# A change to a kernel

A Trainium2 kernel in raw Bass. Each change is traced through the code before it is run; then its result is given, and at the end why.

## The inputs

From the reference program:

~~~python
D_MODEL = 1024
BATCH = 1
SEQ = 512
DEPTH = 2
D_MIX = D_MODEL
DN_HEADS = 4
DN_DK = 128
DN_DV = 128
DN_CONV = 4
DN_CHUNK = 64
DN_WIDTH = DN_HEADS * DN_DV
DN_KEY_WIDTH = DN_HEADS * DN_DK
GLA_HEADS = 4
GLA_DK = 64
GLA_DV = 128
GLA_GATE_RANK = 16
GLA_TAU = 16.0
GLA_CHUNK = 16
GLA_WIDTH = GLA_HEADS * GLA_DV
GLA_KEY_WIDTH = GLA_HEADS * GLA_DK
IN_SIZES = (DN_KEY_WIDTH, DN_KEY_WIDTH, DN_WIDTH,
            DN_WIDTH,
            DN_HEADS, DN_HEADS,
            GLA_KEY_WIDTH, GLA_KEY_WIDTH, GLA_WIDTH,
            GLA_WIDTH,
            GLA_GATE_RANK)
D_IN_PROJ = 3 * 512 + 512 + 4 + 4 + 256 + 256 + 512 + 512 + 16
DEEPNORM_ALPHA = (2.0 * DEPTH) ** 0.25
DEEPNORM_BETA = (8.0 * DEPTH) ** -0.25
NORM_EPS = 1e-6
N_MIXERS = 3
BLOCK = 128
EPS = 1e-6
NEG = -1e30
SB_HEADS = 16
SB_HEAD_DIM = 64
DIL_GROUPS = ((128, 1), (512, 4), (2048, 16))
DIL_HEADS = 8
DIL_HEAD_DIM = 64
N_BUCKETS = 32
BUCKET_MAX_DIST = 2048
MLA_HEADS = 16
MLA_Q_RANK = 384
def setup_inputs(seed=0):
    out = dict(first_inputs(seed))
    for name, value in second_inputs(seed + 1).items():
        if name != "x":
            out[name + "_2"] = value
    return out
def setup_inputs(seed=0):
    import zlib
    import numpy as np
    out = dict(_drawn_inputs(seed))
    spreads = {}
    factors = {'gla_gate_b': 3.691, 'dn_norm_g': 7.785, 'gla_norm_g': 8.0}
    for name, (base, spread) in spreads.items():
        noise = np.random.default_rng([zlib.crc32(name.encode()), seed]).standard_normal(out[name].shape)
        drawn = base * np.exp(spread * noise) if base else spread * noise
        out[name] = __import__('jax').numpy.asarray(drawn.astype(out[name].dtype))
    for name, factor in factors.items():
        out[name] = (out[name] * factor).astype(out[name].dtype)
    return out
~~~

## The kernel

This version passes the check below. Parts that the changes do not touch are left out, as marked.

~~~python
import math
from collections import Counter, namedtuple
from contextlib import ExitStack, contextmanager
import numpy as np
import concourse.bass as bass
from concourse import mybir
F32 = mybir.dt.float32
F32R = mybir.dt.float32r
I32 = mybir.dt.int32
ALU = mybir.AluOpType
ACT = mybir.ActivationFunctionType
AX_X = mybir.AxisListType.X
P = 128
# ... lines 14 to 16 left out
TT = T // P
LAYERS = 2
CHUNK = 2048
NORM_EPS = 1e-6
HEADS = 4
# ... lines 22 to 30 left out
DIL_HEADS = 8
DIL_GROUPS = 3
DIL_RATES = (1, 4, 16)
ORDER = (1, 4, 4)
# ... lines 35 to 62 left out
LEVELS = (1, 2, 4, 8, 16, 32, 64)
# ... lines 64 to 71 left out
H_RESET = H_LEVEL + 2 * P * len(LEVELS)
# ... lines 73 to 79 left out
def constants():
# ... lines 81 to 94 left out
    for n, s in enumerate(LEVELS):
# ... lines 96 to 152 left out
class Stream:
    def __init__(self, k, weights, base, chunks, cols, pieces, inputs, source, ahead, ready=0):
# ... lines 155 to 158 left out
        self.weights, self.base, self.chunks, self.cols = weights, base, chunks, cols
# ... lines 160 to 163 left out
    def load(self, sp, s, between=None):
        def body(i):
            for u in range(2):
# ... lines 167 to 171 left out
                sp.dma_start(self.raw[:, u, 0:self.cols], self.weights[self.base + c]).then_inc(self.landed[u], 16)
# ... lines 173 to 180 left out
        if self.ahead is not None:
            weights, index, cols = self.ahead
            for u in range(2):
                sp.wait_ge(s.split, self.chunks - 1 + u - self.ready)
                sp.dma_start(self.raw[:, u, 0:cols], weights[index + u]).then_inc(self.next_landed[u], 16)
# ... lines 186 to 188 left out
    def high(self, act, s, c, u):
# ... lines 190 to 192 left out
        act.copy(self.whi[:, u, 0:self.cols], self.raw[:, u, 0:self.cols]).then_inc(s.high, 1)
# ... lines 194 to 198 left out
    def low(self, dve, s, c, u):
        dve.wait_ge(s.high, c + 1 - self.ready)
        dve.tensor_tensor(self.wlo[:, u, 0:self.cols], self.raw[:, u, 0:self.cols],
                          self.whi[:, u, 0:self.cols].bitcast(F32), ALU.subtract).then_inc(s.split, 1)
# ... lines 203 to 244 left out
            pe.matmul(out, a[0], w[0][:, b], start=k == 0, stop=False)
            pe.matmul(out, a[1], w[0][:, b], start=False, stop=False)
            mm = pe.matmul(out, a[0], w[1][:, b], start=False, stop=k == KD - 1)
        return mm
    def token_block(self, pe, out, u, t, b, k):
        w = [x[:, u, b * T:(b + 1) * T] for x in (self.whi, self.wlo)]
        a = [x[:, k, t * P:(t + 1) * P] for x in (self.ahi, self.alo)]
        pe.matmul(out, a[0], w[0], start=k == 0, stop=False)
        pe.matmul(out, a[1], w[0], start=False, stop=False)
        return pe.matmul(out, a[0], w[1], start=False, stop=k == KD - 1)
    def wake(self, pe):
        for _ in range(WAKE):
            pe.matmul(self.k.ps[:, 6], self.k.x[:, 0, 0:P], self.k.x[:, 1], start=True, stop=True)
    def products(self, pe, s, i, ps, freed=None, per_tile=1):
        for u in range(2):
            pe.wait_ge(s.split, 2 * i + u + 1)
            for n in range(2):
                tile = 4 * i + 2 * u + n
                if not (static(i) and i == 0):
                    pe.wait_ge(freed or s.freed, per_tile * (tile - 3))
                out = ps[:, 2 * u + n]
                self.feature_tile(pe, out, u, KD * n, KD, 0, True, True,
                                  s.in_lo if static(i) and tile == 0 else None).then_inc(s.made, 1)
    def token_products(self, pe, s, i, ps, tokens=None):
        for u in range(2):
            pe.wait_ge(s.split, 2 * i + u + 1)
            for t in range(TT):
                if u == 0:
                    pe.wait_ge(s.freed, 4 * i + t - 3)
                mm = self.token_tile(pe, ps[:, t], u, t, tokens)
                if u == 1:
                    mm.then_inc(s.made, 1)
GEMM = ("split", "in_hi", "in_lo", "high", "made", "freed")
@contextmanager
def operands(nc, k, inputs):
    with ExitStack() as stack:
        k.ahi = stack.enter_context(sbuf(nc, "inputs_high", [P, inputs, T], F32R))
        k.alo = stack.enter_context(sbuf(nc, "inputs_low", [P, inputs, T], F32R))
        yield
        k.landed, k.next_landed = k.next_landed, k.landed
def hybrid_projections(nc, k, layer, h, gla):
    ps, par, con, x = k.ps, h.par, k.con, k.x
    ident, ones, eps = con[:, K_IDENT:K_IDENT + P], con[:, K_ONES:K_ONES + P], con[:, K_EPS:K_EPS + 1]
    reset = k.hcon[:, H_RESET:H_RESET + T]
    taps = par[:, C_TAP:C_TAP + 4 * QKV].rearrange("p (w c a) -> p w c a", w=4, a=1)
    n_levels = len(LEVELS)
    n_pairs = TT * (n_levels + 1)
# ... lines 292 to 298 stand in the diff
        y = stack.enter_context(sbuf(nc, "conv", [P, 4, T], F32))
        sq = stack.enter_context(sbuf(nc, "squares", [P, 4, T], F32))
        inv = stack.enter_context(sbuf(nc, "inverse_norm", [P, 4, T], F32))
        small = stack.enter_context(sbuf(nc, "gate_rank_and_logits", [P, T], F32))
        gt = stack.enter_context(sbuf(nc, "gate_steps", [P, 8, 16], F32))
        ba = h.ba[:].rearrange("p (t c) -> p t c", t=TT)
        def b16(n):
            return gt[:, n].rearrange("p (t h) -> p t h", t=TT)
# ... lines 307 to 312 stand in the diff
        bsum = lx
        q, kk = h.gqk[:, 0:2], h.gqk[:, 2:4]
        cq = [v.rearrange("p f (t i) -> p (f t) i", i=P) for v in (bsum, kend)]
        def lower(v, n):
            return v.rearrange("p h (b i) -> p (h b) i", i=2 * LEVELS[n])[:, :, 0:LEVELS[n]]
# ... lines 318 to 324 stand in the diff
            return [j for j in range(n_pairs) if 2 + pair_place(j) // (2 * KD) == c]
        with nc.Block() as block:
            def park(sp):
                sp.wait_ge(s.new_x, KD)
                sp.dma_start(k.x_parked, x[:]).then_inc(s.parked, 16)
            @block.sync
            def _(sp):
                if layer == 0:
                    for u in range(2):
                        sp.wait_ge(k.x_landed[u], 16)
                    sp.dma_start(k.x_parked, x[:]).then_inc(s.parked, 16)
                    st.load(sp, s)
                    sp.wait_ge(k.late, 80)
                else:
                    st.load(sp, s, lambda: park(sp))
            @block.tensor
            def _(pe):
# ... lines 342 to 367 stand in the diff
                    if j >= 4:
                        pe.wait_ge(s.inv_ln, j - 3)
                    elif j == 0:
                        pe.wait_ge(s.taken, n_pairs)
                        pe.wait_ge(s.turned_read, 2)
                        pe.wait_ge(s.gcol, 1)
                    pe.matmul(ps[:, 4 + j % 4], ones, sq[:, j % 4], start=True, stop=True).then_inc(s.square_sum, 1)
                def beside(c, b):
                    if 2 <= c < first_conv:
                        for j in pairs_of(c):
                            if pair_place(j) == 2 * KD * (c - 2) + b:
                                pair(j)
                    elif c == 7 and b == 8:
                        pe.wait_ge(s.k_end, 1)
                        pe.wait_ge(s.taken, n_pairs)
                        for f in range(2):
                            for t in range(TT):
                                mm = pe.transpose(ps[:, 4 + f, t * P:(t + 1) * P], kend[:, f, t * P:(t + 1) * P], ident)
                            mm.then_inc(s.turned, 1)
                    elif c == 8 and b == 8:
                        pe.wait_ge(s.g_ready, 1)
                        pe.matmul(ps[:, 6, 0:16], k.hcon[:, H_INCL:H_INCL + P], h.g[:].rearrange("p t h -> p (t h)"),
                                  start=True, stop=True).then_inc(s.gcol_sum, 1)
                    elif c in (9, 10) and b in (5, 13):
                        sum_squares(2 * (c - 9) + b // 8)
                    elif c == 12 and b in (3, 6, 9, 12):
                        sum_squares(3 + b // 3)
                def small_rows(tiles):
                    for j in tiles:
                        if layer == 0 and j % (KD // 2) == 0:
                            pe.wait_ge(k.x_landed[j // (KD // 2)], 16)
                        part = slice(ROW_TILE * (j % ROW_TILES), ROW_TILE * (j % ROW_TILES + 1))
                        mm = pe.matmul(ps[part, 4], par[:, C_SMALL + j * N_SMALL:C_SMALL + (j + 1) * N_SMALL],
                                       x[:, j], start=j < ROW_TILES, stop=j >= KD - ROW_TILES)
                        if j == KD - 1:
                            mm.then_inc(s.small, 1)
                def logits():
                    pe.wait_ge(s.small_out, 1)
                    for f in range(2):
                        mm = pe.matmul(ps[:, 6 + f], h.w2[:, f * P:(f + 1) * P], small[:], start=True, stop=True)
                    mm.then_inc(s.logits, 1)
                if layer == 0:
                    pe.wait_ge(k.first_params, 32)
                    small_rows(range(KD))
                behind = 3
                for step in range(KD + behind):
                    if step < KD:
# ... lines 415 to 460 left out
            def _(act):
                def falls(n):
                    act.wait_ge(s.apart, 2 * n + 2)
                    act.activation(fall[:, n % 2], fall[:, n % 2], ACT.Exp, scale=1.0 / GLA_TAU).then_inc(s.falls, 1)
# ... lines 465 to 549 left out
                for slot in range(2):
                    act.copy(ks[:, slot], kk).then_inc(s.slot_filled, 1)
                    if layer:
                        falls(slot)
                        if slot == 0:
                            st.high(act, s, 3, 1)
                if layer == 0:
                    falls(0)
                    falls(1)
                    st.high(act, s, 3, 1)
                falls(2)
                gla_v(0)
                st.high(act, s, 4, 0)
                gla_v(1)
                gla_v(2)
                falls(3)
                gla_v(3)
                act.wait_ge(s.parked, 16)
                act.wait_ge(s.in_lo, KD)
                for c in range(4, first_conv):
                    st.high(act, s, c + 1, (c + 1) % 2)
                    if c == 5:
                        falls(5)
                    elif c == 6:
                        act.activation(gla.q_sum[:], bsum, ACT.Exp, scale=1.0 / GLA_TAU).then_inc(s.end_exp, 1)
                        act.wait_ge(s.end_arg, 1)
                        act.activation(kend, kend, ACT.Exp, scale=1.0 / GLA_TAU).then_inc(s.end_exp, 1)
                        act.activation(gla.f_last[:], cq[0][:, :, P - 1].rearrange("p (f t) -> p f t", f=2), ACT.Exp,
                                       scale=1.0 / GLA_TAU).then_inc(s.end_exp, 1)
                    gate(2 * c)
                    if c == 5:
                        falls(6)
                    if c == 4:
                        falls(4)
                        act.wait_ge(s.small_out, 2)
                        act.activation(b16(0), ba[:, :, 0:HEADS], ACT.Exp, scale=-1.0).then_inc(s.gate_act, 1)
                        act.activation(gt[:, 7, 0:HEADS], par[:, C_ALOG:C_ALOG + HEADS], ACT.Exp).then_inc(s.gate_act, 1)
                    gate(2 * c + 1)
                    if c == 4:
                        act.wait_ge(s.gate_dve, 1)
                        act.activation(b16(2), b16(1), ACT.Abs).then_inc(s.gate_act, 1)
                    if c == 5:
                        act.wait_ge(s.gate_act, 3)
                        act.activation(b16(3), b16(2), ACT.Exp, scale=-1.0).then_inc(s.gate_act, 1)
                        act.wait_ge(s.gate_act, 4)
                        act.activation(b16(4), b16(3), ACT.Ln, bias=con[:, K_ONE:K_ONE + 1]).then_inc(s.gate_act, 1)
                for c in range(first_conv, end_conv):
# ... lines 597 to 603 stand in the diff
                            act.wait_ge(s.turned, f + 1)
                            act.copy(gla.k_end[:, :, f], ps[:, 4 + f].rearrange("p (t d) -> p t d", t=TT)) \
                                .then_inc(s.turned_read, 1)
                    if c == 12:
                        inverse(4)
                        inverse(5)
                    tap(tile)
                    if c == 12:
                        inverse(6)
                        inverse(7)
                    tap(tile + 1)
                    if c < 11:
                        for n in range(2):
                            silu(tile + n)
                            if c < 10:
                                act.wait_ge(s.freed, tile + n + 9)
                                act.activation(x[:, tile + n], x[:, tile + n], ACT.Silu).then_inc(s.z_silu, 1)
                        for n in range(2):
                            square(tile + n)
                    elif c == 11:
                        exp_and_log(act)
                        for j in range(4):
                            inverse(j)
                for tile in range(8, QKV):
                    silu(tile)
                last_gate(6)
                last_gate(7)
            @block.vector
            def _(dve):
                def take(j):
                    n, t = j // TT, j % TT
                    dve.wait_ge(s.pair, j + 1)
                    b = pair_bank(j)
                    if n:
# ... lines 638 to 644 stand in the diff
                        dve.wait_ge(s.filled, 1)
                        dst = gla.scores[:, t].rearrange("p (y f) i -> p y f i", y=2)
                        src = ps[:, b:b + 2, 0:2 * P].rearrange("p y (f i) -> p y f i", f=2)
                        mask = ident.bitcast(I32).unsqueeze(1).unsqueeze(1).to_broadcast([P, 2, 2, P])
                    dve.copy_predicated(dst, mask, src).then_inc(s.taken, 1)
                def apart(n):
                    size = LEVELS[n]
                    low, up = (part(bsum, n) for part in (lower, upper))
# ... lines 653 to 659 stand in the diff
                    dve.wait_ge(s.tap, tile + 1)
                    for back in (1, 2, 3):
                        if back > 1:
                            dve.wait_ge(s.conv, 3 * tile + back - 1)
                        dve.scalar_tensor_tensor(y[:, tile % 4, back:], ps[:, (2 * first_conv + tile) % 4, 0:T - back], taps[:, 3 - back, tile],
                                                 y[:, tile % 4, back:], ALU.mult, ALU.add).then_inc(s.conv, 1)
                def normed(j):
                    dve.wait_ge(s.inv_norm, j + 1)
                    dve.tensor_tensor(h.qkv[:, j], h.qkv[:, j], inv[:, j % 4], ALU.mult).then_inc(s.normed, 1)
                if layer == 0:
                    dve.memset(gla.scores[:], 0.0).then_inc(s.filled, 1)
                    st.low(dve, s, 0, 0)
                    st.input_low(dve, s, 0, KD // 2)
                    st.low(dve, s, 1, 1)
                    st.input_low(dve, s, KD // 2, KD)
                    dve.wait_ge(k.late, 80)
                else:
                    for j in range(KD):
                        if j >= 3:
                            dve.wait_ge(s.left_over, j - 2)
                        dve.tensor_tensor(x[:, j], x[:, j], k.norm[:, 1], ALU.mult).then_inc(s.scaled_x, 1)
                        if j + 3 < KD:
                            dve.tensor_tensor(x[:, j + 3], x[:, j + 3], k.norm[:, 0], ALU.subtract).then_inc(s.left_over, 1)
                        if j >= 1:
                            dve.wait_ge(s.new_x, j)
                            st.input_low(dve, s, j - 1, j)
                        if j == 2:
                            st.low(dve, s, 1, 1)
                    dve.wait_ge(s.new_x, KD)
                    st.input_low(dve, s, KD - 1, KD)
                    dve.memset(gla.scores[:], 0.0).then_inc(s.filled, 1)
                dve.wait_ge(s.act_step, 5)
                dve.scalar_tensor_tensor(lx, lx, 0.0, la, ALU.min, ALU.subtract).then_inc(s.log_f, 1)
                dve.wait_ge(s.log_f, 1)
                for f in range(2):
                    dve.tensor_tensor_scan(bsum[:, f], reset, lx[:, f], 0.0, ALU.mult, ALU.add).then_inc(s.sums, 1)
                if layer:
                    st.low(dve, s, 2, 0)
                dve.wait_ge(s.sums, 2)
                apart(0)
                apart(1)
                if layer == 0:
                    st.low(dve, s, 2, 0)
                for c in range(2, first_conv):
                    if c != 3:
                        st.low(dve, s, c + 1, (c + 1) % 2)
                    if c == 4:
                        dve.wait_ge(s.small_out, 2)
                        dtb = par[:, C_DTB:C_DTB + HEADS].unsqueeze(1).to_broadcast([P, TT, HEADS])
                        dve.tensor_tensor(b16(1), ba[:, :, HEADS:], dtb, ALU.add).then_inc(s.gate_dve, 1)
                    elif c == 6:
                        dve.wait_ge(s.gate_act, 1)
                        dve.tensor_scalar(b16(5), b16(0), 1.0, None, ALU.add).then_inc(s.gate_dve, 1)
                        dve.wait_ge(s.gate_dve, 2)
                        dve.reciprocal(h.beta[:], b16(5)).then_inc(s.gate_dve, 1)
                        dve.wait_ge(s.gate_act, 5)
                        dve.scalar_tensor_tensor(b16(6), b16(1), 0.0, b16(4), ALU.max, ALU.add).then_inc(s.gate_dve, 1)
                        dve.wait_ge(s.gate_dve, 4)
                        rate = gt[:, 7, 0:HEADS].unsqueeze(1).to_broadcast([P, TT, HEADS])
                        dve.scalar_tensor_tensor(h.g[:], b16(6), -1.0, rate, ALU.mult, ALU.mult).then_inc(s.g_ready, 1)
                    for j in pairs_of(c):
                        take(j)
                        if j == 7:
                            st.low(dve, s, 4, 0)
# ... lines 724 to 730 stand in the diff
                            dve.wait_ge(s.end_exp, 2)
                            dve.tensor_tensor(kend, kend, kk, ALU.mult).then_inc(s.k_end, 1)
                dve.tensor_tensor(gla.q_sum[:], gla.q_sum[:], q, ALU.mult).then_inc(s.end_arg, 1)
                for c in range(first_conv, end_conv):
                    tile = 2 * (c - first_conv)
                    st.low(dve, s, c + 1, (c + 1) % 2)
                    if c == 12:
                        normed(4)
                        normed(5)
                    conv(tile)
                    if c == 12:
                        normed(6)
                        normed(7)
                    conv(tile + 1)
                    if c == 8:
                        dve.wait_ge(s.gcol_sum, 1)
                        dve.tensor_copy(h.gcol[:], ps[:, 6, 0:16].rearrange("p (t h) -> p t h", t=TT)).then_inc(s.gcol, 1)
                    if c == 11:
                        for j in range(4):
# ... lines 750 to 755 stand in the diff
                    if n < 2:
# ... lines 757 to 766 stand in the diff
    ps, par, con = k.ps, h.par, k.con
    ident, incl = con[:, K_IDENT:K_IDENT + P], k.hcon[:, H_INCL:H_INCL + P]
    q, kk, v = h.qkv[:, 0:4], h.qkv[:, 4:8], h.qkv[:, 8:12]
    with ExitStack() as stack, phase(
            nc, "row", "row_exp", "diff", "row_read", "decay", "masked", "kb", "scaled", "turned", "turned_read",
            "last_arg", "last_exp", "pair", "pair_read", "coupled") as s:
        def sb(name, shape):
            return stack.enter_context(sbuf(nc, name, shape, F32))
        beta, g, gcol = h.beta, h.g, h.gcol
        erow, kb = [k.raw[:, u].rearrange("p (h i) -> p h i", h=HEADS) for u in range(2)]
        decay = a.inv_t
        coupling = v.rearrange("p t (h i) -> p t h i", h=HEADS)
        last = sb("to_last", [P, 2, HEADS, TT])
        with nc.Block() as block:
            @block.scalar
            def _(act):
                def turned(n):
                    hd = n % HEADS
                    act.wait_ge(s.turned, n + 1)
                    for t in range(TT):
                        col = beta[:, t, hd:hd + 1] if n < HEADS else last[:, 1, hd, t:t + 1]
                        dst = a.vb if n < HEADS else a.kdec
                        ins = act.activation(dst[:, t, hd], ps[:, 6 + n % 2, t * P:(t + 1) * P], ACT.Copy, scale=col)
                    ins.then_inc(s.turned_read, 1)
                exp_and_log(act)
                for n in range(HEADS + 1):
                    if n < HEADS:
                        act.wait_ge(s.row, 2 * n + 1)
                        act.activation(erow[:, n], ps[:, (2 * n) % 4], ACT.Exp).then_inc(s.row_exp, 1)
                    if n >= 1:
                        act.wait_ge(s.diff, 4 * n)
                        act.activation(decay[:, :, n - 1], decay[:, :, n - 1], ACT.Exp).then_inc(s.decay, 1)
                    if n < HEADS:
                        turned(n)
                act.wait_ge(s.last_arg, HEADS)
                act.activation(last[:, 1], last[:, 0], ACT.Exp).then_inc(s.last_exp, 1)
                act.wait_ge(s.last_exp, 1)
                for n in range(HEADS, 2 * HEADS):
                    turned(n)
            @block.vector
            def _(dve):
                for n in range(HEADS):
                    row = ps[:, (2 * n) % 4].rearrange("p (t i) -> p t i", t=TT)
                    dve.wait_ge(s.row_exp, n + 1)
                    for t in range(TT):
                        dve.tensor_scalar(decay[:, t, n], row[:, t], gcol[:, t, n:n + 1], 0.0,
                                          ALU.subtract, ALU.min).then_inc(s.diff, 1)
# ... lines 814 to 817 left out
                    dve.tensor_tensor(a.kbg[:, n], kb[:, n], erow[:, n], ALU.mult).then_inc(s.scaled, 1)
                for n in range(2 * TT):
                    t = n % TT
                    dve.wait_ge(s.pair, n + 1)
# ... lines 822 to 826 left out
            def _(pool):
# ... lines 828 to 831 left out
                for n in range(HEADS):
                    pool.wait_ge(s.row_exp, n + 1)
                    pool.tensor_tensor(a.qg[:, n], q[:, n], erow[:, n], ALU.mult).then_inc(s.scaled, 1)
                    pool.tensor_copy(a.elast[:, n], erow[:, n].rearrange("p (t i) -> p t i", t=TT)[:, :, P - 1]) \
                        .then_inc(s.scaled, 1)
# ... lines 837 to 842 left out
            def _(pe):
# ... lines 844 to 852 left out
                def turn(n):
                    src = v if n < HEADS else kk
                    if n >= 2:
                        pe.wait_ge(s.turned_read, n - 1)
                    for t in range(TT):
                        mm = pe.transpose(ps[:, 6 + n % 2, t * P:(t + 1) * P],
                                          src[:, n % HEADS, t * P:(t + 1) * P], ident)
# ... lines 860 to 873 left out
                for n in range(2 * TT):
                    cols = slice((n % TT) * P, (n % TT + 1) * P)
                    if n >= 2:
                        pe.wait_ge(s.pair_read, n - 1)
                    for hd in range(HEADS):
                        mm = pe.matmul(ps[:, n % 2, hd * P:(hd + 1) * P], kk[:, hd, cols],
                                       (kb if n < TT else q)[:, hd, cols], start=True, stop=True)
                    mm.then_inc(s.pair, 1)
                    if n in (1, 3):
                        turn(HEADS + 2 + n // 2)
def solve(nc, k, layer, h, a):
    ps, con = k.ps, k.con
    ident = con[:, K_IDENT:K_IDENT + P]
    n_levels = len(LEVELS)
    last = n_levels - 1
    mid = last - 1
    half, quarter = P // 2, P // 4
    first_step, steps, behind = TT, TT * n_levels, 2
    with ExitStack() as stack, phase(
# ... lines 893 to 897 left out
        def lower(v, n):
            return v.rearrange("p h (b i) -> p (h b) i", i=2 * LEVELS[n])[:, :, 0:LEVELS[n]]
        def upper(v, n):
            return v.rearrange("p h (b i) -> p (h b) i", i=2 * LEVELS[n])[:, :, LEVELS[n]:]
        def corners():
            return [slice(half * r, half * r + half) for r in range(2)]
        def halves(r):
            return slice(half * r, half * r + quarter), slice(half * r + quarter, half * (r + 1))
# ... lines 906 to 909 left out
        with nc.Block() as block:
# ... lines 911 to 988 left out
            def _(dve):
# ... lines 990 to 994 left out
                def update(n, t):
# ... lines 996 to 1006 left out
                    else:
                        xl = lower(x[:, t], n)
                        dve.tensor_tensor(xl, xl, lower(both_bank(t, 0), n), ALU.subtract).then_inc(s.inv, 1)
                        xu, new = upper(xt[:, t], n), upper(both_bank(t, 1), n)
# ... lines 1011 to 1025 left out
def scans(nc, k, h, a, gla, squares):
    ps = k.ps
    with ExitStack() as stack, phase(nc, "zero", "carried", "rest", "solved", "values", "out", "out_copy", "added", "state",
# ... lines 1029 to 1035 left out
        with nc.Block() as block:
            @block.tensor
            def _(pe):
                def gla_adds(t):
                    for hd in range(HEADS):
                        mm = pe.matmul(bank(4 + 2 * (t % 2))[:, hd], gla.k_end[:, t, hd // 2],
                                       h.gv[:, t, hd * P:(hd + 1) * P], start=True, stop=True)
                    mm.then_inc(s.gla_added, 1)
                def gla_outputs(t, heads, last):
                    cols = slice(t * P, (t + 1) * P)
                    for hd in heads:
                        out = bank(5 + 2 * (t % 2))[:, hd]
                        if t:
                            pe.matmul(out, gst[:, hd], gla.q_sum[:, hd // 2, cols], start=True, stop=False)
# ... lines 1050 to 1052 left out
                for t in range(TT):
                    cols = slice(t * P, (t + 1) * P)
                    st = states[t % 2]
                    if t:
                        pe.wait_ge(s.state, HEADS * (t - 1) + 1)
                        for hd in range(HEADS):
                            mm = pe.matmul(bank(0)[:, hd], a.kbg[:, hd, cols], st[:, hd], start=True, stop=True)
# ... lines 1060 to 1081 left out
                    for hd in range(HEADS):
                        if t:
                            pe.matmul(bank(3)[:, hd], st[:, hd], a.qg[:, hd, cols], start=True, stop=False)
# ... lines 1085 to 1090 left out
            def _(dve):
# ... lines 1092 to 1107 left out
                def gla_state(t, heads):
                    for hd in heads:
                        rows = slice(64 * (hd % 2), 64 * (hd % 2) + 64)
                        dve.scalar_tensor_tensor(gst[rows, hd], gst[rows, hd], gla.f_last[rows, hd // 2, t:t + 1],
                                                 bank(4 + 2 * (t % 2))[rows, hd], ALU.mult, ALU.add) \
# ... lines 1113 to 1117 left out
                for y in range(2):
                    rows = slice(64 * y, 64 * y + 64)
                    dve.tensor_copy(gst.rearrange("p (f y) i -> p y f i", y=2)[rows, y],
                                    bank(4).rearrange("p (f y) i -> p y f i", y=2)[rows, y]).then_inc(s.gla_state, 1)
# ... lines 1122 to 1139 left out
                for mixer in range(2):
                    heads, cols = slice(mixer * HEADS, (mixer + 1) * HEADS), slice(end * P, (end + 1) * P)
                    dve.wait_ge(copied(mixer), end + 1)
                    dve.tensor_tensor(squares[mixer][:, :, cols], h.qkv[:, heads, cols], h.qkv[:, heads, cols],
# ... lines 1144 to 1160 left out
            def _(pool):
                for t in range(end):
                    for mixer in range(2):
                        heads, cols = slice(mixer * HEADS, (mixer + 1) * HEADS), slice(t * P, (t + 1) * P)
                        pool.wait_ge(copied(mixer), t + 1)
                        pool.tensor_tensor(squares[mixer][:, :, cols], h.qkv[:, heads, cols], h.qkv[:, heads, cols],
                                           ALU.mult).then_inc(s.squared, 1)
def gate_outputs(dve, s, k, h, t, mixers, copied=None):
    for mixer in mixers:
        gain = C_GLG if mixer else C_DNG
        heads, cols = slice(mixer * HEADS, (mixer + 1) * HEADS), slice(t * P, (t + 1) * P)
        if copied is not None:
            dve.wait_ge(copied(mixer), t + 1)
        dve.scalar_tensor_tensor(k.x[:, heads, cols], h.qkv[:, heads, cols], h.par[:, gain:gain + 1],
                                 k.x[:, heads, cols], ALU.mult, ALU.mult).then_inc(s.gated, 1)
def norms_and_output(nc, k, layer, h, squares):
    ps, con, par, x = k.ps, k.con, h.par, k.x
# ... lines 1178 to 1181 left out
    with operands(nc, k, KD), ExitStack() as stack, phase(
# ... lines 1183 to 1185 left out
        before = stack.enter_context(sbuf(nc, "residual_back", [P, KD, T], F32))
# ... lines 1187 to 1191 left out
        def strip(hd):
            return slice(ROW_TILE * hd, ROW_TILE * (hd + 1))
        with nc.Block() as block:
# ... lines 1195 to 1199 left out
            def _(pe):
                def sums(mixer):
# ... lines 1202 to 1213 left out
                sums(0)
                sums(1)
# ... lines 1216 to 1363 left out
    ps = k.ps
# ... lines 1365 to 1421 left out
def hybrid_layer(nc, k, layer):
    with ExitStack() as stack:
# ... lines 1424 to 1430 left out
        with ExitStack() as inner:
            def sb2(name, shape):
                return inner.enter_context(sbuf(nc, name, shape, F32))
            gla = named(scores=sb2("gla_scores", [P, TT, HEADS, P]), q_sum=sb2("q_sum", [P, 2, T]),
                        f_last=sb2("f_last", [P, 2, TT]), k_end=sb2("k_end", [P, TT, 2, P]))
# ... lines 1436 to 1462 left out
def rms_norm(nc, k, m, gain, store):
    ps, x = k.ps, k.x
    ident = k.con[:, K_IDENT:K_IDENT + P]
    by_pool, by_tensor, by_vector = (0, 2, 4, 5), (1, 3, 6), (7,)
    with phase(nc, "scaled", "scaled_in_bank", "summed", "done", "done_act", "done_pool", "stored") as s:
        with nc.Block() as block:
# ... lines 1469 to 1476 left out
            def _(pe):
                for n, j in enumerate(by_tensor):
                    pe.matmul(ps[:, n], ident, x[:, j], start=True, stop=False)
                for n, j in enumerate(by_tensor):
                    pe.wait_ge(s.scaled, j + 1)
# ... lines 1482 to 1490 left out
            def _(dve):
                for j in range(KD):
# ... lines 1493 to 1498 left out
                    else:
                        dve.scalar_tensor_tensor(m[:, j], m[:, j], g, ps[:, 6], ALU.mult, ALU.mult).then_inc(s.scaled, 1)
            @block.gpsimd
            def _(pool):
                for j in by_pool:
                    pool.wait_ge(s.scaled, j + 1)
                    pool.tensor_tensor(x[:, j], x[:, j], m[:, j], ALU.add).then_inc(s.done_pool, 1)
def stick_projections(nc, k, squares, qk, v):
    ps, con, x = k.ps, k.con, k.x
# ... lines 1508 to 1641 left out
def stick_attention(nc, k, qk, v, out):
    ps, con = k.ps, k.con
# ... lines 1644 to 1648 left out
    earlier = (((0, 0, P, 2 * P),),
               ((0, P, 3 * P, P), (0, 0, P, 2 * P)),
               ((1, 0, 3 * P, P), (0, P, 3 * P, 2 * P), (0, 0, P, 3 * P)))
    with ExitStack() as stack, phase(nc, "z", "capped", "exp", "log", "softplus", "masked", "high", "low", "sums", "weights",
# ... lines 1653 to 1664 left out
        with nc.Block() as block:
            @block.sync
            def _(sp):
                for g, w in enumerate(BIAS_WIDTH):
                    rows = bass.AP(k.bias_rows.tensor, g * DIL_HEADS * 384, [[384, DIL_HEADS], [0, P], [1, w]])
                    sp.dma_start(k.bias_by_row[g], rows).then_inc(s.bias_repeated, 16)
                sp.wait_ge(s.bias_repeated, 16 * DIL_GROUPS)
            @block.tensor
            def _(pe):
                def scores(u):
# ... lines 1675 to 1677 left out
                    for m, (jt, first, end) in enumerate(blocks[n]):
                        for y in range(2):
                            rows = slice(64 * y, 64 * y + 64)
                            mm = pe.matmul(zbank(u)[:, y, first:end], qk[rows, 8 + p, jt * P:(jt + 1) * P],
                                           qk[rows, p, jt * P:], start=m == 0, stop=False, skip_group_check=True)
                    mm.then_inc(s.z, 1)
                def sums(u):
# ... lines 1685 to 1701 left out
                    mm.then_inc(s.sums, 1)
# ... lines 1703 to 1717 left out
                for u in range(n_units + 1):
                    if u < n_units:
                        sums(u)
# ... lines 1721 to 1766 left out
            def _(act):
# ... lines 1768 to 1773 left out
                def weights(u):
                    n = units[u][1]
                    act.wait_ge(s.sums, u + 1)
# ... lines 1777 to 1786 left out
            def _(pool):
# ... lines 1788 to 1792 left out
                for u in range(n_units + 1):
                    if u < n_units:
# ... lines 1795 to 1797 left out
                        if n < 2 and p >= 2:
                            pool.wait_ge(s.sums, per * (p - 1))
                        elif n == 2 and p:
                            pool.wait_ge(s.sums, per * p)
# ... lines 1802 to 1806 left out
def feed_forward(nc, k, layer, m, ahead):
    ps, con, x = k.ps, k.con, k.x
# ... lines 1809 to 1821 left out
        at = C_GAIN + (4 * layer + which) * KD + j
        return k.second[:, at:at + 1]
    with operands(nc, k, KD), ExitStack() as stack, phase(
            nc, "split", "high", "made", "freed", "in_hi", "in_lo", "x_sum", "x_ln", "inv_x", "scaled",
# ... lines 1826 to 1838 left out
        def load(sp, c):
            if c > 2:
                sp.wait_ge(s.split, c - 2)
            if c >= chunks:
                weights, index, cols = ahead
                sp.dma_start(raw[:, c % 2, 0:cols], weights[index + c - chunks]).then_inc(k.next_landed[c % 2], 16)
# ... lines 1845 to 1850 left out
        def high(act, c):
# ... lines 1852 to 1857 left out
            cols = CHUNK if is_up(c) else down_cols
# ... lines 1859 to 1861 left out
            act.copy(whi[:, c % 2, 0:cols], raw[:, c % 2, 0:cols]).then_inc(s.high, 1)
        def low(dve, c):
# ... lines 1864 to 1870 left out
            cols = CHUNK if is_up(c) else down_cols
            dve.wait_ge(s.high, c)
            dve.tensor_tensor(wlo[:, c % 2, 0:cols], raw[:, c % 2, 0:cols], whi[:, c % 2, 0:cols].bitcast(F32),
# ... lines 1874 to 1881 left out
        with nc.Block() as block:
# ... lines 1883 to 2011 left out
            def _(dve):
# ... lines 2013 to 2016 left out
                for j in range(KD):
                    dve.scalar_tensor_tensor(m[:, j], m[:, j], gain(1, j), k.norm[:, 0], ALU.mult, ALU.mult) \
                        .then_inc(s.scaled, 1)
                    if j >= 1:
                        in_low(j - 1)
                    dve.wait_ge(s.scaled, j + 1)
# ... lines 2023 to 2102 left out
def unit_scores(pe, out, q, kk, unit):
    g, t, h0, heads, keys = unit
    for hd in range(h0, h0 + heads):
        rows = slice(64 * (hd % 2), 64 * (hd % 2) + 64)
        at = (hd - h0) // 2 * keys * P
        mm = pe.matmul(out[:, hd % 2, at:at + keys * P], q[rows, g, t, hd // 2],
                       kk[rows, g, t + 1 - keys:t + 1, hd // 2], start=True, stop=True)
# ... lines 2110 to 2119 left out
def dilated_projections(nc, k, m, inv, squares, q, kk, v, tables, spare, stats):
    ps, con, x = k.ps, k.con, k.x
# ... lines 2122 to 2134 left out
    with operands(nc, k, KD), ExitStack() as stack, phase(
            nc, *GEMM, "v_freed", "x_sum", "inv_ln", "inv_x", "scaled", "new_x", "square", "added",
# ... lines 2137 to 2146 left out
        with nc.Block() as block:
# ... lines 2148 to 2165 left out
            def _(pe):
# ... lines 2167 to 2172 left out
                def beside(slot):
                    for n in units_at(slot):
# ... lines 2175 to 2180 left out
                    if slot == CLASSED_SLOT:
# ... lines 2182 to 2269 left out
            def _(dve):
# ... lines 2271 to 2274 left out
                def evacuate(tile):
                    g, of_q, f = tile // 8, tile % 8 < 4, tile % 4
                    dst = (q if of_q else kk)[:, g, :, f]
                    src, scale = [x.rearrange("p (t i) -> p t i", t=TT) if g == 0 else by_class(x, ORDER[g])
                                  for x in (bank(tile), inv)]
                    dve.wait_ge(s.made, tile + 1)
                    if of_q:
                        dve.scalar_tensor_tensor(dst, src, 64 ** -0.5, scale, ALU.mult, ALU.mult).then_inc(s.freed, 1)
                    else:
                        dve.tensor_tensor(dst, src, scale, ALU.mult).then_inc(s.freed, 1)
                for j in range(KD):
                    dve.scalar_tensor_tensor(m[:, j], m[:, j], gain(3, j), k.norm[:, 0], ALU.mult, ALU.mult) \
                        .then_inc(s.scaled, 1)
                    if j >= 1:
                        in_low(j - 1)
                    dve.wait_ge(s.scaled, j + 1)
# ... lines 2291 to 2296 left out
                def biased(slot):
                    for n in units_at(slot):
# ... lines 2299 to 2363 left out
def dilated_output(nc, k, q, kk, v, spare, out, ahead):
    ps, con = k.ps, k.con
# ... lines 2366 to 2368 left out
    with operands(nc, k, TT), ExitStack() as stack, phase(
# ... lines 2370 to 2383 left out
        with nc.Block() as block:
# ... lines 2385 to 2389 left out
            def _(pe):
# ... lines 2391 to 2417 left out
                for t in range(TT):
                    rows = slice(32 * t, 32 * t + 32)
                    for c in range(4):
                        mm = pe.matmul(ps[:, t, 0:DIL_HEADS], spread[rows, c], w.e[rows, 0, c], start=c == 0, stop=c == 3)
# ... lines 2422 to 2518 left out
def start(nc, k, x_t, w_stream, layer_params, gate_w2, second_params, rel_bias, bucket_onehot, consts):
# ... lines 2520 to 2522 left out
    k.bias_rows = nc.dram_tensor("bias_rows", (DIL_GROUPS, DIL_HEADS, 384), F32, kind="Internal").ap()
    with ExitStack() as stack, phase(nc, "biases", "ones", "rows", "copied") as s:
        rb = stack.enter_context(sbuf(nc, "bias_by_bucket", [N_BUCKETS + 1, DIL_GROUPS * DIL_HEADS], F32))
        onehot = stack.enter_context(sbuf(nc, "bucket_onehot", [N_BUCKETS + 1, DIL_GROUPS, 384], F32))
        rows = k.first_rows
        with nc.Block() as block:
            @block.sync
            def _(sp):
# ... lines 2531 to 2543 left out
                sp.dma_start(k.bias_rows.rearrange("g h c -> h g c"), rows[:]).then_inc(k.late, 16)
            @block.tensor
            def _(pe):
                pe.wait_ge(s.biases, 32)
                pe.wait_ge(s.ones, 1)
                for g in range(DIL_GROUPS):
                    pe.matmul(k.ps[0:DIL_HEADS, g, 0:384], rb[:, g * DIL_HEADS:(g + 1) * DIL_HEADS], onehot[:, g],
                              start=True, stop=True).then_inc(s.rows, 1)
            @block.vector
            def _(dve):
                dve.memset(rb[N_BUCKETS:N_BUCKETS + 1], 1.0).then_inc(s.ones, 1)
                for g in range(DIL_GROUPS):
                    dve.wait_ge(s.rows, g + 1)
                    dve.tensor_copy(rows[:, g], k.ps[0:DIL_HEADS, g, 0:384]).then_inc(s.copied, 1)
# ... lines 2558 to 2571 left out
        k.ps = stack.enter_context(nc.psum_tensor("psum", [P, 8, T], F32))
# ... lines 2573 to 2602 left out
    at = np.cumsum([0, 1536, 512, 8, 512, 512, 512, 16])
# ... lines 2604 to 2642 left out
~~~

## The check

Each version is built for the chip and then run in the instruction-level simulator with its race detector on. The run must end, and the outputs must be finite and agree with the reference within bounds. A version can fail by a data race, a semaphore race, a deadlock, NaN or inf, wrong values, a read of memory that it has not written, or a refusal by the build. The simulator fills memory that was never written with NaN and refuses most reads of bytes that still belong to an earlier tile.

## Change 1, to the kernel above

~~~diff
--- before.py
+++ after.py
@@ -292,7 +292,7 @@
     first_conv, end_conv = PROJ_CHUNKS - 1 - QKV // 2, PROJ_CHUNKS - 1
     with operands(nc, k, KD), ExitStack() as stack, phase(
             nc, *GEMM, "parked", "tap", "conv", "silu", "small", "small_out", "logits", "small_turned", "act_step", "log_f",
-            "sums", "filled", "slot_filled", "apart", "falls", "scaled", "pair", "taken", "end_arg", "end_exp", "k_end",
+            "sums", "filled", "slot_filled", "apart", "falls", "scaled", "zeroed", "pair", "taken", "end_arg", "end_exp", "k_end",
             "turned", "turned_read", "square", "square_sum", "inv_ln", "inv_norm", "normed", "z_silu", "gate_act", "gate_dve",
             "g_ready", "gcol_sum", "gcol", "left_over", "scaled_x", "new_x",
             landed=k.landed if layer else [*k.landed, *k.x_landed, k.first_params, k.late]) as s:
@@ -307,6 +307,7 @@
         st = Stream(k, k.w_stream, layer * HYBRID_CHUNKS, PROJ_CHUNKS, CHUNK, 2, KD, x,
                     None, 1 if layer else 0)
         fall, qs, ks = [h.qkv[:, 4 * n:4 * n + 4].rearrange("p (s f) i -> p s f i", s=2) for n in range(3)]
+        apart_q = qs.rearrange("p s f (t y i) -> p s (f t) y i", t=TT, y=2)
         kend = h.qkv[:, 2:4]
         lx = gla.k_end[:].rearrange("p t f d -> p (t f d)").rearrange("p (f i) -> p f i", f=2)
         la = gla.q_sum[:]
@@ -318,7 +319,9 @@
         def upper(v, n):
             return v.rearrange("p h (b i) -> p (h b) i", i=2 * LEVELS[n])[:, :, LEVELS[n]:]
         def pair_bank(j):
-            return 4 + 2 * (j % 2)
+            return 4 + (2 * (j % 2) if j < TT else j % 4)
+        def taken_by(j):
+            return j - 1 if j <= TT else max(j - 3, 3 if j == TT + 1 else 0, 4 if j == TT + 2 else 0)
         def pair_place(j):
             return 2 + (5 * j) // 2
         def pairs_of(c):
@@ -342,26 +345,27 @@
                 def pair(j):
                     n, t = j // TT, j % TT
                     if n:
-                        pe.wait_ge(s.scaled, 2 * n)
+                        pe.wait_ge(s.scaled, 3 * n)
+                        if j < 2 * TT:
+                            pe.wait_ge(s.zeroed, 2)
                     else:
                         pe.wait_ge(s.freed, TT)
                     if j >= 2:
-                        pe.wait_ge(s.taken, j - 1)
+                        pe.wait_ge(s.taken, taken_by(j))
                     else:
                         pe.wait_ge(s.act_step, 2)
                         pe.wait_ge(s.small_out, 2)
                     cols = slice(t * P, (t + 1) * P)
-                    for hd in range(HEADS):
-                        rows = slice(64 * (hd % 2), 64 * (hd % 2) + 64)
-                        if n:
-                            ka, qa, wide = ks[:, (n - 1) % 2], qs[:, (n - 1) % 2], P // 2
-                            moving = qa[rows, hd // 2, cols].rearrange("p (b i) -> p b i", i=2 * LEVELS[n - 1])
-                            moving = moving[:, :, LEVELS[n - 1]:]
-                        else:
-                            ka, moving, wide = kk, q[rows, hd // 2, cols], P
-                        f = hd // 2
-                        mm = pe.matmul(ps[:, pair_bank(j) + hd % 2, f * wide:(f + 1) * wide], ka[rows, f, cols], moving,
-                                       start=True, stop=True)
+                    if n:
+                        out = ps[:, pair_bank(j), 0:2 * P].rearrange("p (y f i) -> p f y i", y=2, f=2)
+                        for f in range(2):
+                            mm = pe.matmul(out[:, f], ks[:, (n - 1) % 2, f, cols], apart_q[:, (n - 1) % 2, f * TT + t],
+                                           start=True, stop=True)
+                    else:
+                        for hd in range(HEADS):
+                            rows, f = slice(64 * (hd % 2), 64 * (hd % 2) + 64), hd // 2
+                            mm = pe.matmul(ps[:, pair_bank(j) + hd % 2, f * P:(f + 1) * P], kk[rows, f, cols],
+                                           q[rows, f, cols], start=True, stop=True)
                     mm.then_inc(s.pair, 1)
                 def sum_squares(j):
                     pe.wait_ge(s.square, j + 1)
@@ -597,7 +601,7 @@
                     tile = 2 * (c - first_conv)
                     st.high(act, s, c + 1, (c + 1) % 2)
                     if c == 7:
-                        act.wait_ge(s.scaled, 2 * n_levels)
+                        act.wait_ge(s.scaled, 3 * n_levels)
                         act.wait_ge(s.pair, n_pairs)
                         act.wait_ge(s.end_exp, 3)
                         for f in range(2):
@@ -638,7 +642,7 @@
                         dve.wait_ge(s.taken, j - TT + 1)
                         size = LEVELS[n - 1]
                         dst = gla.scores[:, t].rearrange("p (y f) (b i) -> p y (f b) i", y=2, i=2 * size)[:, :, :, size:]
-                        src = ps[:, b:b + 2, 0:P].rearrange("p y (c i) -> p y c i", i=size)
+                        src = ps[:, b, 0:2 * P].rearrange("p (y c i) -> p y c i", y=2, i=size)
                         mask = level_mask_of(k.hcon, n - 1, 2).bitcast(I32).rearrange("p (c i) -> p c i", i=2 * size)
                         mask = mask[:, :, size:].unsqueeze(1).to_broadcast([P, 2, P // size, size])
                     else:
@@ -653,7 +657,7 @@
                     fl, fu = (part(fall[:, n % 2], n) for part in (lower, upper))
                     middle = low[:, :, size - 1:size].to_broadcast([P, T // size, size])
                     if n >= 2:
-                        dve.wait_ge(s.scaled, 2 * n - 2)
+                        dve.wait_ge(s.scaled, 3 * n - 3)
                     dve.tensor_tensor(fl, middle, low, ALU.subtract).then_inc(s.apart, 1)
                     dve.tensor_tensor(fu, up, middle, ALU.subtract).then_inc(s.apart, 1)
                 def conv(tile):
@@ -724,7 +728,7 @@
                         if j % TT == 0 and TT <= j < TT * (n_levels - 1):
                             apart(j // TT + 1)
                         elif j == 25:
-                            dve.wait_ge(s.scaled, 2 * (n_levels - 1))
+                            dve.wait_ge(s.scaled, 3 * (n_levels - 1))
                             dve.tensor_tensor(cq[1], cq[0][:, :, P - 1:P].to_broadcast([P, 8, P]), cq[0],
                                               ALU.subtract).then_inc(s.end_arg, 1)
                         elif j == 30:
@@ -750,6 +754,14 @@
                             normed(j)
             @block.gpsimd
             def _(pool):
+                def later_queries(v, n):
+                    size = LEVELS[n]
+                    return v.rearrange("p f (t b i) -> p (f t) b i", t=TT, i=2 * size)[:, :, :, size:]
+                def queries(n, y):
+                    rows, slot = slice(64 * y, 64 * y + 64), n % 2
+                    here = apart_q[rows, slot, :, y].rearrange("p g (b i) -> p g b i", i=LEVELS[n])
+                    pool.tensor_tensor(here, later_queries(q, n)[rows], later_queries(fall[:, slot], n)[rows],
+                                       ALU.mult).then_inc(s.scaled, 1)
                 def scale(n):
                     slot = n % 2
                     pool.wait_ge(s.falls, n + 1)
@@ -757,10 +769,19 @@
                         pool.wait_ge(s.slot_filled, n + 1)
                     else:
                         pool.wait_ge(s.pair, 4 * n)
-                    pool.tensor_tensor(upper(qs[:, slot], n), upper(q, n), upper(fall[:, slot], n), ALU.mult) \
-                        .then_inc(s.scaled, 1)
+                    if n:
+                        pool.wait_ge(s.scaled, 3 * n)
+                    queries(n, 0)
                     pool.tensor_tensor(lower(ks[:, slot], n), lower(kk, n), lower(fall[:, slot], n), ALU.mult) \
                         .then_inc(s.scaled, 1)
+                    pool.wait_ge(s.scaled, 3 * n + 2)
+                    queries(n, 1)
+                for y in range(2):
+                    rows = slice(64 * y, 64 * y + 64)
+                    if y:
+                        pool.wait_ge(s.zeroed, 1)
+                    pool.memset(apart_q[rows, :, :, 1 - y], 0.0).then_inc(s.zeroed, 1)
+                pool.wait_ge(s.zeroed, 2)
                 for n in range(n_levels):
                     scale(n)
 def delta_gates(nc, k, h, a):
~~~

### Trace

1. The hunks in order.
- Phase list: adds the semaphore "zeroed".
- `apart_q`: view of `qs` (`h.qkv[:, 4:8]`) as [P, slot 2, (f t) 8, y 2, i 64].
- `pair_bank`: banks 4/6 for j < 4, then 4 + j % 4; new `taken_by`.
- `pair`: `s.scaled` wait 2n to 3n, new `s.zeroed` wait, `taken_by(j)`; for n ≥ 1, two full-depth matmuls into one bank.
- ScalarE wait before the `turned` copies: 14 to 21.
- `take`: `src` is one bank, columns 0:256.
- `apart` wait 2n−2 to 3n−3; j == 25 wait 12 to 18.
- Pool: `queries`, three increments per `scale`, two memsets first.

2. Constants. TT = 4 (T = 512, `s.pair, 4 * n`), n_levels = 7, n_pairs = 32. `scale(n)` raises `s.scaled` to 3n+1 (queries y=0), 3n+2 (ks), 3n+3 (queries y=1); the total is 21.

3. Do the values match the old form? Per slot 8·2·64 = 1024 floats, equal to f 2 × i 512. Head hd = 2f + y lives on partitions 64y..64y+63 of `q[:, f]`. `queries(n, y)` writes rows y, block y, shape [64, 8, 64/size, size]; `later_queries` gives (f t) 8, b = 128/(2·size), upper half of size elements: the same shape. The memsets zero rows y, block 1−y, in both slots, and nothing rewrites those blocks during the pairs. Contracting 128 partitions of `ks[:, slot, f, cols]` against block y therefore sums only head 2f+y. `out[:, f]` puts (y, i) at column 128y + 64f + i; `src` splits 256 columns as y 2, c = 128/size, and c is (f b) as in `dst`. The layout agrees.

4. Two `start=True` matmuls share a bank: f=0 writes columns 0:64 and 128:192, f=1 writes 64:128 and 192:256. The Trainium skill, page "PSUM — Partial Sum Buffer", states that the first-matmul flag clears bits over the bank and not data. Neither group accumulates, so f=0's columns survive. Output is 128 fp32 columns, inside one bank; the moving operand has 128 elements to match.

5. Is a bank overwritten before its reader is done? `s.taken` is raised by `take` alone, in order of j.
- j=2, 3: banks 4,5 and 6,7, waits 1 and 2, covering take(0), take(1).
- j=4: bank 4, `taken_by` = 3, take(2) read 4,5.
- j=5: bank 5, max(2,3,0) = 3, take(2) again.
- j=6: bank 6, max(3,0,4) = 4, take(3) read 6,7.
- j=7: bank 7, 4, take(3).
- j=8: bank 4, 5, take(4). j=31: bank 7, 28, take(27).
Up to four pairs are in flight, each in its own bank, so a take never shares a bank with a running pair. Later users of banks 4 to 7 (the transposes at c == 7, `sum_squares(0)`) wait `s.taken, n_pairs`. The waits are looser than before, so no cycle is added here.

6. The `s.scaled` waits. `pair` at level n waits 3n, all of scale(n−1), slot (n−1) % 2. `apart(n)` overwrites `fall[:, n % 2]`, last read by scale(n−2), complete at 3(n−2)+3 = 3n−3. At j == 25 `kend` is `h.qkv[:, 2:4]`, `fall` slot 1, last read by scale(5), complete at 18 = 3·6. ScalarE waits 21, the total. Inside Pool, scale(n) waits 3n before its first op and 3n+2 before its third. The ops at 3n+1 and 3n+2 have no wait between them, but no wait names 3n+1 except `apart`-style values, which are all multiples of 3; every threshold is a multiple of 3 or 3n+2, reached by one set of increments only. `s.zeroed`: 1 then 2, chained by `pool.wait_ge(s.zeroed, 1)`. Both semaphores are unambiguous.

7. Slot reuse: scale(n ≥ 2) waits `s.pair, 4 * n`, pairs 0..4n−1, which includes level n−1, the reader of slot n % 2 written by scale(n−2). For n=2: 8 pairs, level 1 is j=4..7. Covered.

8. The memsets are the first Pool instructions of the block and carry no wait. Who else touches `h.qkv[:, 4:8]` in this phase before scale(0)? In the passing code the first writer of `qs` was scale(0), behind `s.falls` and `s.slot_filled`. The printed lines give ScalarE `fall` (qkv 0:4) and `ks` (8:12), VectorE `fall` and `kend`; none names 4:8 until `normed(4)`..`normed(7)` and `silu`, which run in the c ≥ first_conv loop behind `act.wait_ge(s.scaled, 3 * n_levels)` and `act.wait_ge(s.pair, n_pairs)` at c == 7. `normed(j)` follows `s.inv_norm`, raised later by ScalarE. The early steps (`lx`, `la`, `small`) use `gla.k_end`, `gla.q_sum` and their own tile. The allocation of `h.qkv` and the body of `phase` are left out. The order memset, then matmul, is given by `pe.wait_ge(s.zeroed, 2)` for j = 4..7; later pairs are issued after it on the same queue, and also wait `s.scaled`, raised only after `pool.wait_ge(s.zeroed, 2)`.

9. Is every byte the new matmul reads written? The moving operand `apart_q[:, slot, f*TT+t]` is zeros on one half of each block and `queries` output on the other; all 128 × 128 elements are written. The stationary `ks[:, slot, f, cols]` is filled whole by `act.copy(ks[:, slot], kk)` behind `s.slot_filled`, over all 128 partitions. Zero times a finite key is zero: `lower(fall)` holds exp of middle − low, a line the change leaves alone, and the other head's keys are the ones that head's own scores use. No new NaN arises.

10. Operand legality. Pool operands are SBUF only. `here` is partition plus (g, b, i), steps 128, size, 1; the inputs merge (f t) at step 128 since 512 = 4·128, so three free dims each. Both inputs and the output start at partition 0 or 64 alike, so each core reads and writes its own partitions; the Trainium skill, page "GPSIMD Engine Reference", warns only of reads across cores. The memset pattern is (s 2, g 8, i 64), start partition 0 or 64. `take` has one PSUM input, with the same ranks as before. The matmul output has two free dims with runs of 64 fp32; the skill describes strided outputs as setting bits only on addressed columns. One more semaphore is small growth; the total cannot be formed from the printed lines.

11. Deadlock: scale(0) needs falls(0) and slot_filled; pair(4) needs scale(0); `apart(2)` follows take(4) and waits 3; scale(2) needs falls(2) and 8 pairs. The chain is the old one with rescaled counts, and each count is reached.

12. Weighing. Values, banks and counts all close. The riskiest new access is the unwaited memset of `apart_q`, read by the pair matmuls, closed by `pe.wait_ge(s.zeroed, 2)`; next is the bank reuse at j=5 and j=6, closed by `taken_by`. The forecast is a pass, with a refusal of a strided operand or a race on the early memset as the residual risks.

Verdict before the run: it passes the check (chance of passing: 80 in 100).

### Result

The version passed the check. It also gave the right result on a Trainium2 chip.

## Why change 1 passed

A near version failed with a data race:

~~~text
RaceCondition: Serialization hazard (Pool instruction with Q7 core 0 reading SBUF partitions 64-79 then Pool instruction with Q7 core 4 reading SBUF partitions 64-79): the earlier instruction is Pool instruction #9 and engine Pool is only synchronized with Pool instructions through #4 when the current instruction issues; two Q7 cores both reading, or both writing, the same 16 SBUF partitions at the same time can corrupt data and hang the Pool engine (seen on trn2 hardware). Make the Pool engine wait for the earlier instruction's completion before it issues the current one.
Earlier instruction:
[cut]
~~~

From that version to this one:

~~~diff
--- before.py
+++ after.py
@@ -758,4 +758,9 @@
                     size = LEVELS[n]
                     return v.rearrange("p f (t b i) -> p (f t) b i", t=TT, i=2 * size)[:, :, :, size:]
+                def queries(n, y):
+                    rows, slot = slice(64 * y, 64 * y + 64), n % 2
+                    here = apart_q[rows, slot, :, y].rearrange("p g (b i) -> p g b i", i=LEVELS[n])
+                    pool.tensor_tensor(here, later_queries(q, n)[rows], later_queries(fall[:, slot], n)[rows],
+                                       ALU.mult).then_inc(s.scaled, 1)
                 def scale(n):
                     slot = n % 2
@@ -765,14 +770,17 @@
                     else:
                         pool.wait_ge(s.pair, 4 * n)
-                    for y in range(2):
-                        rows = slice(64 * y, 64 * y + 64)
-                        here = apart_q[rows, slot, :, y].rearrange("p g (b i) -> p g b i", i=LEVELS[n])
-                        pool.tensor_tensor(here, later_queries(q, n)[rows], later_queries(fall[:, slot], n)[rows],
-                                           ALU.mult).then_inc(s.scaled, 1)
+                    if n:
+                        pool.wait_ge(s.scaled, 3 * n)
+                    queries(n, 0)
                     pool.tensor_tensor(lower(ks[:, slot], n), lower(kk, n), lower(fall[:, slot], n), ALU.mult) \
                         .then_inc(s.scaled, 1)
+                    pool.wait_ge(s.scaled, 3 * n + 2)
+                    queries(n, 1)
                 for y in range(2):
                     rows = slice(64 * y, 64 * y + 64)
+                    if y:
+                        pool.wait_ge(s.zeroed, 1)
                     pool.memset(apart_q[rows, :, :, 1 - y], 0.0).then_inc(s.zeroed, 1)
+                pool.wait_ge(s.zeroed, 2)
                 for n in range(n_levels):
                     scale(n)
~~~

The easiest break is on Pool. The change adds instructions on half the partitions (`rows = slice(64 * y, 64 * y + 64)`) beside the full-width `ks` op. The message states the rule: two Q7 cores both reading, or both writing, the same 16 partitions at once is a hazard. It shows Q7 core 0 reading partitions 64-79. On trn2 this has been seen to corrupt data and hang the engine, as the message says; no chip run of the near version is shown.

In the near version the y=1 query op was followed unwaited by the full-width `ks` op. Both read the `fall` slot on rows 64-127. They match the pair reported: only the y=1 query op reads from a start at partition 64, and only the `ks` op reads full width. The old code had only full-width ops here, so each core kept its own partitions.

The passing version fences the y=1 op on both sides. `pool.wait_ge(s.scaled, 3 * n + 2)` precedes `queries(n, 1)`, and `pool.wait_ge(s.scaled, 3 * n)` holds the next `scale` until it completes. The one unwaited pair, `queries(n, 0)` then `ks`, starts at partition 0 both times. The memsets are chained by `s.zeroed` 1 and 2. Removing any single wait was not run.

The trace in hindsight. The banks and counts of steps 5 and 6 recount correctly, but step 6 checked the Pool waits only as thresholds and missed the hazard they close. Step 10 is false: "each core reads and writes its own partitions"; the message shows core 0 reading partitions 64-79. Step 6's "except `apart`-style values" is false: 3n−3 never equals 3m+1, so no wait names such a value. Step 8's "carry no wait" is false of the second memset, which stands behind `pool.wait_ge(s.zeroed, 1)`. Step 8 also rested on the left-out allocation of `h.qkv` and `phase`; step 10 left the semaphore total unformed. The result settles both closing doubts: no refusal of the strided operands, no race on the early memset.

To carry over. When a change gives Pool an instruction starting at partition 64 beside full-width Pool instructions, check that a completion wait or a drain stands on each side of it, since two cores reading the same 16 partitions is reported as a hazard even without a write.
